# A change to a kernel

A Trainium2 kernel in raw Bass. Each change is traced through the code before it is run; then its result is given, and at the end why.

## The inputs

From the reference program:

~~~python
D_MODEL = 1024
BATCH = 1
SEQ = 512
DEPTH = 2
D_MLSTM = D_MODEL
N_MLSTM_HEADS = 4
MLSTM_HEAD_DIM = D_MLSTM // N_MLSTM_HEADS
D_CONV = D_MODEL
N_CONV_GROUPS = 8
D_MIX = D_MLSTM + D_CONV
D_IN_PROJ = 2 * D_MLSTM + 2 * D_CONV
MLSTM_CONV_K = 4
CONFORMER_CONV_K = 31
CHUNK = 128
D_FF = 4 * D_MODEL
N_ADA = 6
EPS = 1e-6
DEPTH_2 = 1
GRID_W = 64
CTX_LEN = 256
CONV_W = 1024
CONV_K = 3
N_HEADS = 16
HEAD_DIM = 64
ATTN_W = N_HEADS * HEAD_DIM
WIN_ROWS_MAX = 8
WIN_COLS = 16
ROPE_BASE = 10000.0
N_BRANCH = 2
IN_SIZES = [CONV_W] * 4 + [ATTN_W] * 4 + [D_MODEL] * N_BRANCH
IN_COLS = sum(IN_SIZES)
K_OFF = 4 * CONV_W + ATTN_W
V_END = 4 * CONV_W + 3 * ATTN_W
_drawn_inputs = setup_inputs
def setup_inputs(seed=0):
    out = dict(first_inputs(seed))
    for name, value in second_inputs(seed + 1).items():
        if name != "x":
            out[name + "_2"] = value
    return out
def setup_inputs(seed=0):
    import zlib
    import numpy as np
    out = dict(_drawn_inputs(seed))
    spreads = {}
    factors = {'b_conv_m': 4.333,
     'g_mh': 3.238,
     'b_dw': 3.922,
     'b_cn': 7.292,
     'conv_b_2': 8.0,
     'rpb_2': 8.0}
    for name, (base, spread) in spreads.items():
        noise = np.random.default_rng([zlib.crc32(name.encode()), seed]).standard_normal(out[name].shape)
        drawn = base * np.exp(spread * noise) if base else spread * noise
        out[name] = __import__('jax').numpy.asarray(drawn.astype(out[name].dtype))
    for name, factor in factors.items():
        out[name] = (out[name] * factor).astype(out[name].dtype)
    return out
~~~

## The kernel

This version passes the check below. Parts that the changes do not touch are left out, as marked.

~~~python
from collections import deque
from contextlib import ExitStack
import numpy as np
import concourse.bass as bass
from concourse import mybir
F32 = mybir.dt.float32
BF16 = mybir.dt.bfloat16
F32R = mybir.dt.float32r
ALU = mybir.AluOpType
ACT = mybir.ActivationFunctionType
AX = mybir.AxisListType
P = 128
D = 1024
T = 512
DT = D // P
DEPTH = 2
HEADS, HEAD_D = 4, 256
CONV_M, CONV_G = 4, 31
# ... lines 19 to 23 left out
ROWS = T // GRID
# ... lines 25 to 27 left out
CH_COLS = P // ROWS
N_CH = T // P
K_COLS = 32
K_START = [0, 8, 24, 32]
TOEP = 48
RPB_W = 64
# ... lines 34 to 36 left out
RAW, HL, PIECE = 4, 2, 1024
# ... lines 38 to 53 left out
    def mark(self, *key):
        self.count += self.step
        assert self.place.setdefault(key, self.count) == self.count, key
        return self.sem
    def at(self, *key):
        return self.sem, self.place.get(key, 0)
# ... lines 60 to 64 left out
    def wait_ge(self, sem, value):
        if isinstance(self.e, Dry):
            return
        assert value > 0, sem.name
        if self.seen.get(sem.name, 0) < value:
            self.seen[sem.name] = value
            self.engine.wait_ge(sem, value)
def block(key, src, is_split):
    src = src.rearrange("(k p) n -> p k n", p=P)
    return key, [[(0, PIECE, src[:, k:k + 2, :])] for k in (0, 2)], is_split
def by_vector(name, g):
    return name == "ada1" or name == "ada0" and g >= 10
def two_ranges(key, srcs):
    parts = [(256 * i, src.rearrange("(k p) n -> p k n", p=P)) for i, src in enumerate(srcs)]
    return key, [[(col, None, src[:, k:k + 2, :]) for col, src in parts] for k in (0, 2)], True
def weight_plan(A):
# ... lines 81 to 94 left out
    for l in range(DEPTH):
        rest = deque(gemv_blocks("ada0", A["w_ada"][0], 4, 10) if l == 0 else [])
        def some(n, of):
            return [of.popleft() for _ in range(min(n, len(of)))]
        w_in = A["w_in"][l]
        for pair in range(4):
            for kh in range(2):
                plan.append(two_ranges((f"glu{l}{pair}", 0, kh),
                                       [w_in[512 * kh:512 * kh + 512, col + 256 * pair:col + 256 * pair + 256]
                                        for col in (GLU_B, GLU_A)]))
                plan.extend(some(1, rest))
        for half in range(2):
            gemm_blocks(f"x_m{l}{half}", w_in, 0, DT, X_M + 512 * half, 1, some(2, rest))
# ... lines 108 to 119 left out
        for step in MLP_ORDER:
            q = int(step[-1])
            if step[:2] == "up":
                gemm_blocks(f"{step}_{l}", A["w_ff1"][l], 0, DT, q * 1024, 2, some(4, follow))
            else:
                gemm_blocks(f"{step}_{l}", A["w_ff2"][l], q * 1024, DT, 0, 2, some(4, follow))
# ... lines 126 to 129 left out
    for half in range(2):
        for key, col in (("z_a", 3072), ("b_gate", 0), ("c_gate", 1024), ("x_in", 2048)):
            gemm_blocks(f"{key}{half}", w2, 0, DT, col + 512 * half, 1)
    gemm_blocks("g_a", w2, 0, DT, 8192, 2)
# ... lines 134 to 141 stand in the diff
    order = [("taps", 3)]
    def add(what, i, *steps):
        order.extend((what, i, step) for step in steps)
    def norms(step, *tiles):
        for i in tiles:
# ... lines 147 to 150 left out
    order.append(("taps", 3))
# ... lines 152 to 178 left out
def build(nc, A, out):
    ctx = ExitStack()
    with ctx:
# ... lines 182 to 188 left out
        def at(name, slot, shape, dtype=F32, part=0):
            return nc.alloc_sbuf_tensor_at(name, shape, dtype, offset=base + int(slot * SLOT) + 4 * part)
# ... lines 191 to 216 left out
        mod = [column(48) for _ in range(DEPTH)]
        mod2, mod2c = column(24), column(16)
        s_mix, s_mlp, g_mixo, g_mlpo = ([column(8) for _ in range(DEPTH)] for _ in range(4))
# ... lines 220 to 225 left out
        tmpf = [at(f"tmp{i}", 92 + i, [P, T]) for i in range(8)]
        sq_ring, rstd, mod_tmp, ssum = tmpf[0:2], tmpf[2], tmpf[3:7], tmpf[7]
        h_hi = [at(f"h_hi{i}", 35 + i, [P, T], F32R) for i in range(DT)]
# ... lines 229 to 235 stand in the diff
        x_f = [at(f"x_m_f{i}", 96 + i, [P, T]) for i in range(3)]
        acc4 = [at(f"acc4_{i}", 92 + i, [P, T]) for i in range(4)]
# ... lines 238 to 245 left out
        a_hi = [at(f"a_hi{i}", 51, [P, T], F32R, part=(CONV_G + 1 + T) * i) for i in range(DT)]
        a_lo = [at(f"a_lo{i}", 24 + i, [P, T], F32R) for i in range(DT)]
        a_sq = [at(f"a_sq{i}", 60 + i, [P, T]) for i in range(2)]
        a_rstd = [at(f"a_rstd{i}", 62 + i, [P, T]) for i in range(2)]
        x_old = at("x_old", 60, [P, DT, T])
        gates_sb = at("gates", 75, [P, T])
        row_t, row_lf, row_ones = (at(n, s, [4, T]) for n, s in (("row_t", 96), ("row_lf", 97), ("row_ones", 98)))
        row_negm, row_em = at("row_negm", 100, [4, T]), at("row_em", 75, [4, T])
        row_b, row_c = at("row_b", 101, [4, T]), at("row_c", 102, [4, T])
        v_t2 = [at(f"v_t{i}", 69 + 3 * i, [P, N_CH, HEAD_D + 1]) for i in range(2)]
        y_t2 = [at(f"y_t{i}", 47 + 2 * i, [P, N_CH, HEAD_D]) for i in range(2)]
        pt2 = [[at(f"p_t{i}{j}", (96, 66)[i], [P, T - P * j], part=sum(T - P * n for n in range(j)))
                for j in range(N_CH)] for i in range(2)]
# ... lines 259 to 318 left out
        tap, tap_product, pool_tap = signal("vector_tap"), signal("tap_product"), signal("pool_tap")
# ... lines 320 to 323 left out
        gates_ready, lf_act, row_step, rows_ready = (signal(n) for n in ("gates_ready", "forget_log", "row_step",
                                                                         "rows_ready"))
# ... lines 326 to 368 left out
        class Banks:
# ... lines 370 to 382 left out
            def take(self, key, drained):
                i = self.oldest()
                if self.ends[i] is not None:
                    before, which = self.ends[i]
                    pe.wait_ge(*before.at(*which))
# ... lines 388 to 447 left out
        class Taps:
            def __init__(self, taps, do):
                self.taps, self.do, self.n, self.limit = taps, do, 0, 0
            def run(self, n):
                for _ in range(min(n, self.limit - self.n)):
                    self.do(*self.taps[self.n])
                    self.n += 1
        banks = Banks()
# ... lines 456 to 459 left out
        def half_of(bank, s):
# ... lines 461 to 463 left out
            pair = (*bank[:-1], n - n % 2, s)
# ... lines 465 to 468 left out
        def tensor_program():
# ... lines 470 to 544 left out
            def gemm_steps(key, group, kt, rhs, bank, drained, ctx_rhs=None, ctx_bank=None, ctx_drained=None,
                           late=False, by_pieces=False):
                tiles = [4 * group + m for m in range(4)]
                ps = [None if late else banks.take(bank(n), drained(n)) for n in tiles]
# ... lines 549 to 551 left out
                for kh in range(n_kh):
# ... lines 553 to 557 left out
                    for ks in [range(4)] if whole else [range(2), range(2, 4)]:
                        block_ready(blk, range(2) if whole else [ks[0] // 2])
                        for m in range(4):
                            for k in ks:
                                yield
                                if ps[m] is None:
                                    ps[m] = banks.take(bank(tiles[m]), drained(tiles[m]))
# ... lines 565 to 568 left out
                            if last_kh and k == 3:
                                mm.then_inc(full.mark(*bank(tiles[m])), 1)
# ... lines 571 to 595 left out
            def gemm(*args, **more):
                for _ in gemm_steps(*args, **more):
                    pass
            def h_tile(c):
                return lambda k, s=1: (h_hi[k][:, :], h_lo[k][:, :], h_ready.at(c, k, s))
            def columns_of_params(which, tiles):
# ... lines 602 to 606 left out
                m.then_inc(banks.close(("params", which)), 1)
# ... lines 608 to 652 left out
            def last_group(last, beside_b):
# ... lines 654 to 657 left out
                pair = [take_pairs(0), take_pairs(1) if n_kh > 2 else None]
# ... lines 659 to 683 left out
                for j in range(2):
                    kh = n_kh - 2 + j
                    blk = (key, 1, kh)
                    for m in range(4):
                        for do, *which in beside_b.get((j, m), ()):
                            do(*which)
                        for k in range(4):
                            mm = half(pair[1][m // 2][:, HALF[m % 2]], blk, m, k, rhs(4 * kh + k), 1,
# ... lines 692 to 699 left out
            def seam(c, last, c2, first, beside=None):
# ... lines 701 to 709 left out
                for j in range(2):
                    blk = (key, 0, j)
                    feed.drop(blk)
                    for k in range(4):
                        block_ready(blk, [k // 2])
                        for m in range(4):
                            if (j, k, m) in beside_a:
                                do, *which = beside_a[j, k, m]
                                do(*which)
# ... lines 719 to 738 left out
            def head(l, hd, step):
# ... lines 740 to 752 left out
                elif step == 1:
# ... lines 754 to 764 left out
                elif step == 2:
                    ps = banks.take(("negm", l, hd), (negm_ready, (l, hd)))
                    pe.wait_ge(*rows_ready.at(l, "negm"))
                    pe.e.matmul(ps[:, :], sel, row_negm[:, :], start=True, stop=True).then_inc(
# ... lines 769 to 771 left out
                elif step == 3:
# ... lines 773 to 782 left out
                elif step == 4:
# ... lines 784 to 786 left out
                            pe.wait_ge(*y_normed.at(l, hd, i))
                            mt = pe.e.transpose(ps[:, i * P:(i + 1) * P], y_t2[r][:, i, m * P:(m + 1) * P], ident[:, :])
                        mt.then_inc(banks.close(("h_t", l, hd, m)), 1)
# ... lines 790 to 796 stand in the diff
                    ps = banks.take(("cn_var", l, i), (cn_ln, (l, i)))
                    pe.wait_ge(*cn_sq.at(l, i))
                    pe.e.matmul(ps[:, :], ones[:, :], a_sq[i % 2][:, :], start=True, stop=True).then_inc(
                        banks.close(("cn_var", l, i)), 1)
            def glu_bank(l, pair):
                return lambda n: ("glu_a", l, 2 * pair + n - 2) if n >= 2 else ("glu_b", l, 2 * pair + n)
            def glu_drained(l, pair):
                return lambda n: (conv_in, (l, 2 * pair + n - 2)) if n >= 2 else (glu_gate, (l, 2 * pair + n))
# ... lines 805 to 810 left out
            def layer(l):
                c = f"mix{l}"
                h = h_tile(c)
                for u in range(2):
                    banks.hold(("conv", l, u))
                for pair in range(1 if l else 0, 4):
                    gemm(f"glu{l}{pair}", 0, DT, h, glu_bank(l, pair), glu_drained(l, pair))
                for half in range(2):
                    gemm(f"x_m{l}{half}", 0, DT, h, lambda n: ("x_m", l, 4 * half + n),
# ... lines 820 to 849 left out
                for u in range(2):
                    banks.give_back(("conv", l, u), (tap, (l, 6 - u, CONV_G - 1)))
# ... lines 852 to 870 left out
                for j in range(N_CH):
                    m = pe.e.transpose(ps[:, 4 * j:4 * j + 4], row_em[:, j * P:(j + 1) * P], ident[0:4, 0:4])
# ... lines 873 to 879 left out
                for what, *which in order:
                    if what == "head":
                        head(l, *which)
                    elif what == "norm":
                        conv_norm(l, *which)
                    elif what == "out":
                        for _ in range(which[0]):
                            next(steps)
                for _ in steps:
# ... lines 889 to 897 left out
                for step in MLP_ORDER:
                    q = int(step[-1])
                    for g in range(1 if step == "up0" else 0, 1 if step == "down3" else 2):
                        if step[:2] == "up":
                            gemm(f"{step}_{l}", g, DT, h, lambda n: ("up", l, q, n), lambda n: (f_ready, (l, q, n)),
# ... lines 903 to 950 left out
            def tile_steps(key, group, rhs, bank, drained):
                feed.both(key, group)
                blocks = [(key, group, kh) for kh in range(2)]
                for part in GATE_PARTS[group]:
                    tiles = [4 * group + m for m in part]
                    ps = [banks.take(bank(n), drained(n)) for n in tiles]
                    for kh, blk in enumerate(blocks):
                        block_ready(blk)
                        for i, m in enumerate(part):
                            for k in range(4):
# ... lines 961 to 967 left out
                                if kh == 1 and k == 3:
                                    read_by[blk, 0] = read_by[blk, 1] = full, bank(tiles[i])
                                    mm.then_inc(banks.close(bank(tiles[i])), 1)
# ... lines 971 to 980 left out
            def second():
# ... lines 982 to 1015 left out
                def v_bank(n):
                    for half in range(2):
                        ps = banks.take(("v_t2", n, half), (v_ready, (n, half)))
                        pe.wait_ge(*v_copied.at(n, N_CH - 1))
                        for w in range(4):
                            i, rows_half = (4 * half + w) // 2, (4 * half + w) % 2
                            src = v_f[:, i, 4 * rows_half:4 * rows_half + 4, :].rearrange("p r c -> p (r c)")
# ... lines 1023 to 1103 left out
        def scalar_program():
            def feed_piece(key, n, piece, is_split, p):
                s = p % RAW
                if is_split:
# ... lines 1108 to 1112 left out
                    if b >= HL:
                        before, which = read_by[split_keys[b - HL], n]
                        act.wait_ge(*before.at(*which))
                    act.e.activation(w_hi[t][:, place], raw[s][:, 0:size], ACT.Copy).then_inc(w_hi_ready.mark(p), 1)
# ... lines 1117 to 1123 left out
            def row_copy(name, g):
# ... lines 1125 to 1127 left out
                act.e.activation(gemv_row[g % 2][:, :], banks.of["gemv", name, g][:, :], ACT.Copy).then_inc(
# ... lines 1129 to 1138 left out
            def gemm(key, group, kt, evac=None, pump=None):
                n_kh = kt // 4
                for kh in range(n_kh):
                    feed.need((key, group, kh))
                    for m in range(4):
                        if m == 1:
                            gemv_copy()
                        if kh == n_kh - 1 and m and evac:
                            evac(4 * group + m - 1)
                        if pump:
                            pump()
                if evac:
                    evac(4 * group + 3)
            def finish_rstd(key, bank, dst, s=None):
# ... lines 1153 to 1156 left out
                act.e.activation(dst, ps[:, cut], ACT.Ln, bias=eps_col, scale=1.0 / D).then_inc(rstd_ln.mark(*key), 1)
                act.wait_ge(*rstd_ln.at(*key))
                act.e.activation(dst, dst, ACT.Exp, scale=-0.5).then_inc(rstd_ready.mark(*key), 1)
# ... lines 1160 to 1225 left out
            def head(l, hd, step):
                r = hd % 2
                pt = pt2[r]
                if step == 0:
                    for jj in range(2):
# ... lines 1231 to 1234 left out
                        act.e.activation(v_t2[r][:, 2 * jj:2 * jj + 2, 0:HEAD_D],
                                         banks.of["v_t", l, hd, jj][:, :].rearrange("p (j n) -> p j n", j=2),
                                         ACT.Copy).then_inc(v_turned.mark(l, hd, jj), 1)
                elif step == 2:
# ... lines 1239 to 1244 left out
                    act.e.activation(negm_bc[:, :], banks.of["negm", l, hd][:, :], ACT.Copy).then_inc(
# ... lines 1246 to 1256 left out
                elif step == 3:
                    ln_exp_table()
                    for i in range(N_CH):
# ... lines 1260 to 1264 left out
                        act.e.activation(col[:, 2:3], col[:, 2:3], ACT.Exp, scale=-0.5).then_inc(
                            hv_scale.mark(l, hd, i), 1)
                elif step == 5:
                    for m in range(2):
                        n = 2 * hd + m
                        act.wait_ge(*hm_gated.at(l, hd, m))
                        act.e.activation(hm_hi[n][:, :], qkv[0, hd, m][:, :], ACT.Copy).then_inc(
                            hm_hi_ready.mark(l, n), 1)
            def conv_norm(l, i, step):
                p, acc, r = par[l], conv_acc[i][:, :], i % 2
# ... lines 1275 to 1278 left out
                elif step == 1:
# ... lines 1280 to 1283 left out
                    act.e.activation(a_rstd[r][:, :], banks.of["cn_var", l, i][:, :], ACT.Ln, bias=eps_col,
                                     scale=1.0 / P).then_inc(cn_ln.mark(l, i), 1)
                    act.wait_ge(*cn_ln.at(l, i))
                    act.e.activation(a_rstd[r][:, :], a_rstd[r][:, :], ACT.Exp, scale=-0.5).then_inc(
                        cn_rstd.mark(l, i), 1)
                else:
# ... lines 1290 to 1294 left out
                    act.e.activation(a_hi[i][:, :], acc, ACT.Copy).then_inc(a_hi_ready.mark(l, i), 1)
            def layer(l):
# ... lines 1297 to 1306 left out
                def pool_product(i, k):
                    w = p[:, W_DW + 8 * k + i:W_DW + 8 * k + i + 1]
                    src = a_pad[i][:, k:k + T]
                    if k == 0:
                        act.wait_ge(*conv_in.at(l, i))
                        act.wait_ge(*spilled.at(l))
                        act.wait_ge(*h_ready.at(c, DT - 1, 1))
# ... lines 1314 to 1322 stand in the diff
                    if n >= 4:
                        act.wait_ge(*conv_in.at(l, n - 4))
                    act.e.activation(sig_b[n % 4][:, :], banks.of["glu_b", l, n][:, :], ACT.Sigmoid).then_inc(
                        glu_gate.mark(l, n), 1)
                for pair in range(4):
# ... lines 1328 to 1336 stand in the diff
                    act.wait_ge(*full.at("x_m", l, n))
                    if n >= 3:
                        act.wait_ge(*conv4.at(l, n - 3, 0))
                        act.wait_ge(*xm_lo_ready.at(l, n - 3))
                    if n >= 4:
                        act.wait_ge(*full.at("qkv", l, 1, 1, 1))
                    ps = banks.of["x_m", l, n]
                    act.e.activation(xm[j][0][:, :], ps[:, :], ACT.Copy).then_inc(xm_hi_ready.mark(l, n), 1)
                    act.e.activation(x_f[r][:, :], ps[:, :], ACT.Copy).then_inc(xm_f.mark(l, n), 1)
                    if n >= 4:
                        act.wait_ge(*xc_ready.at(l, n - 4))
                    w = p[:, W_CONV_M + 8 * (CONV_M - 1) + n:W_CONV_M + 8 * (CONV_M - 1) + n + 1]
                    act.e.activation(acc4[j][:, :], ps[:, :], ACT.Copy, scale=w).then_inc(conv4_first.mark(l, n), 1)
                    waiting.append(n)
                def silu_xc(keep):
                    while len(waiting) > keep:
                        n = waiting.pop(0)
                        j = n % 4
                        acc = acc4[j][:, :]
                        act.wait_ge(*conv4.at(l, n, 0))
                        act.e.activation(acc, acc, ACT.Silu, bias=p[:, B_CONV_M + n:B_CONV_M + n + 1]).then_inc(
                            xc_act.mark(l, n), 1)
                        act.wait_ge(*xc_act.at(l, n))
                        if n >= 4:
                            act.wait_ge(*full.at("qkv", l, 1, 1, 1))
                        act.e.activation(xc[j][0][:, :], acc, ACT.Copy).then_inc(xc_hi_ready.mark(l, n), 1)
                def z(n):
                    act.wait_ge(*full.at("z", l, n))
                    act.wait_ge(*conv_in.at(l, 7))
                    if n >= 4:
# ... lines 1367 to 1377 stand in the diff
                        for s in (2, 0, 1):
                            act.wait_ge(*full.at("qkv", l, s, hd, 1))
                            act.e.activation(qkv[s, hd, 1][:, :], banks.of["qkv", l, s, hd, 1][:, :],
                                             ACT.Copy).then_inc(qkv_act.mark(l, s, hd, 1), 1)
                        taps.run(2)
                taps.run(1)
# ... lines 1384 to 1398 left out
                act.e.activation(row_t[:, :], row_t[:, :], ACT.Exp, scale=-1.0).then_inc(lf_act.mark(l, 1), 1)
# ... lines 1400 to 1405 left out
                act.e.activation(row_em[:, :], row_em[:, :], ACT.Exp, scale=-1.0).then_inc(em_ready.mark(l), 1)
                def w_out(n, s=None):
# ... lines 1408 to 1412 left out
                    act.e.activation(y[n][:, cut], ps, ACT.Copy).then_inc(
# ... lines 1414 to 1416 left out
                for what, *which in order:
                    if what == "head":
                        head(l, *which)
                    elif what == "norm":
                        conv_norm(l, *which)
                    elif what == "taps":
                        taps.run(which[0])
# ... lines 1424 to 1444 left out
                def down_evac(q, n):
                    if q == 0:
                        act.wait_ge(*full.at("down", l, q, n))
                        act.wait_ge(*x_new.at(f"mix{l}", DT - 1, 1))
                        act.e.activation(y[n][:, :], banks.of["down", l, q, n][:, :], ACT.Copy).then_inc(
                            y_copied.mark(c, n, 1), 1)
                    elif q == 3:
# ... lines 1452 to 1457 left out
                for step in MLP_ORDER:
                    q = int(step[-1])
                    for g in range(1 if step == "up0" else 0, 1 if step == "down3" else 2):
                        gemm(f"{step}_{l}", g, DT,
                             (lambda n: up_evac(q, n)) if step[:2] == "up" else (lambda n: down_evac(q, n)))
                if l < DEPTH - 1:
                    seam(c, f"down3_{l}", 2, y_square, f"mix{l + 1}", f"glu{l + 1}0", mod[l + 1][:, 0:8])
# ... lines 1465 to 1481 left out
            def attention_turn(u):
                for t in range(2):
# ... lines 1484 to 1486 left out
                    act.e.activation(prt[2 * (u % 2) + t][:, :], banks.of["turn", u, t][:, :], ACT.Copy).then_inc(
                        p_turned.mark(u, t), 1)
            def second():
                act.wait_ge(*h_ready.at("second", DT - 1, 1))
                act.e.dma_start(x_spill, x_all[:, :, :]).then_inc(spilled.mark("second"), 16)
                def rope_in(key, scale):
                    def evac(n):
# ... lines 1494 to 1497 left out
                        act.e.activation(raw_t[n % 3][:, :], banks.of[key, n][:, :], ACT.Copy, scale=scale).then_inc(
# ... lines 1499 to 1504 left out
                for f in range(1, DT, 2):
                    act.wait_ge(*full.at("ctx_t", f))
                    act.e.activation(c_f[f][:, :], banks.of["ctx_t", f][:, 0:CTX], ACT.Copy).then_inc(
# ... lines 1508 to 1523 left out
                for g in range(2):
                    gemm("k2", g, DT, k_evac)
                    for u in (2 * g, 2 * g + 1):
                        act.wait_ge(*full.at("kc", u))
                        act.e.activation(kc[:, 2 * u:2 * u + 2, :],
                                         banks.of["kc", u][:, :].rearrange("p (a t) -> p a t", a=2),
                                         ACT.Copy).then_inc(kc_ready.mark(u), 1)
                def v_evac(n):
# ... lines 1532 to 1535 left out
                    for i in range(N_CH):
                        act.e.activation(v_f[:, i, :, :], grid[:, :, K_START[i]:K_START[i] + K_COLS],
                                         ACT.Copy).then_inc(v_copied.mark(n, i), 1)
                    if n % 2:
# ... lines 1540 to 1543 left out
                        act.e.activation(vc_f[u % 2][:, :], banks.of["vc", u][:, :], ACT.Copy).then_inc(
# ... lines 1545 to 1547 left out
                def gb_copy(n):
# ... lines 1549 to 1552 left out
                    act.e.activation(sgb[n][:, :], banks.of["g_b", n][:, :], ACT.Copy).then_inc(gb_copied.mark(n), 1)
# ... lines 1554 to 1578 left out
                def zb_evac(n):
# ... lines 1580 to 1586 left out
                    act.e.activation(zo[n][0][:, :], sg[r][:, :], ACT.Copy).then_inc(zo_hi_ready.mark(n), 1)
# ... lines 1588 to 1603 left out
                def cg_evac(n):
# ... lines 1605 to 1607 left out
                    act.e.activation(cg[n % 4][:, :], banks.of["c_gate", n][:, :], ACT.Copy).then_inc(
                        cg_ready.mark(n), 1)
                waiting = []
                def cv_hi(keep):
                    while len(waiting) > keep:
                        n = waiting.pop(0)
                        act.wait_ge(*conv3.at(n, "gated"))
                        act.e.activation(cv[n][0][:, :], ac[n % 4][:, :], ACT.Copy).then_inc(cv_hi_ready.mark(n), 1)
# ... lines 1616 to 1626 left out
                def merge(n):
                    act.wait_ge(*merge_step.at(n, "add"))
                    act.wait_ge(*full.at("g_a", DT - 1))
                    act.e.activation(h_hi[n][:, :], yb[n][:, :], ACT.Copy).then_inc(merged_hi.mark(n), 1)
                for g in range(2):
                    gemm("w_out_conv", g, DT, merge)
                def y2_evac(n, s=None):
# ... lines 1634 to 1638 left out
                    act.e.activation(y2[n][:, cut], ps, ACT.Copy).then_inc(y2_copied.mark(n, i), 1)
                    act.wait_ge(*y2_copied.at(n, i))
                    square_of("second", n, y2[n], s)
                def out_copy(j):
                    act.wait_ge(*full.at("out", j, 1))
                    act.e.activation(y_tok[:, j, 512:1024], banks.of["out", j, 1][:, :], ACT.Copy).then_inc(
# ... lines 1645 to 1663 left out
            for f in range(1, DT, 2):
                act.wait_ge(*full.at("x_t", f))
                act.e.activation(x[f], banks.of["x_t", f][:, :], ACT.Copy).then_inc(x_odd.mark(f), 1)
# ... lines 1667 to 1678 left out
        def vector_program():
            gemv, products, made, due = Gemv(), Gemv(), Gemv(), Gemv()
            rows = []
            def gemv_products():
                for name, g, kh, p in products.take():
                    l = 0 if (name, g) in parts_of[0] else 1
                    acc = banks.of["gemv_sum", l][:, :]
                    for n in range(4):
                        r, i = (p + n // 2) % RAW, 4 * kh + n
                        src = raw[r][:, 512 * (n % 2):512 * (n % 2) + 512]
# ... lines 1689 to 1695 left out
                        if i == 0 and (name, g) == parts_of[l][0]:
                            before, which = banks.before["gemv_sum", l]
                            dve.wait_ge(*before.at(*which))
# ... lines 1699 to 1738 left out
            def gemm(key, group, kt, evac=None, pump=None):
                n_kh = kt // 4
                for kh in range(n_kh):
                    feed.need((key, group, kh))
                    gemv_products()
                    for m in range(4):
                        if kh == n_kh - 1 and m and evac:
                            evac(4 * group + m - 1)
                        if pump:
                            pump(kh)
                if evac:
                    evac(4 * group + 3)
                late_add()
# ... lines 1752 to 1786 left out
            def residual(c, tiles, ready, g, old, half=None):
                cut, i = (slice(0, T), 1) if half is None else (HALF[half], half)
                root = (rstd if half is None else banks.of["sum_square", c])[:, cut]
                def add_old(n):
                    dve.wait_ge(*res_prod.at(c, n, i))
                    dve.e.tensor_tensor(x[n][:, cut], old(n)[:, cut], tiles[n][:, cut], ALU.add).then_inc(
# ... lines 1793 to 1795 left out
                for n in range(DT):
                    dve.wait_ge(*ready(n, 1 if n < 4 else i))
                    dve.e.scalar_tensor_tensor(tiles[n][:, cut], tiles[n][:, cut], g[:, n:n + 1], root, ALU.mult,
# ... lines 1799 to 1828 left out
            def head(l, hd, step):
# ... lines 1830 to 1838 left out
                elif step == 3:
# ... lines 1840 to 1846 left out
                    for i in range(N_CH):
# ... lines 1848 to 1854 left out
                        elif hd:
# ... lines 1856 to 1871 left out
                elif step == 5:
# ... lines 1873 to 1879 left out
            def conv_norm(l, i, step):
                p, acc = par[l], conv_acc[i][:, :]
# ... lines 1882 to 1885 left out
                elif step == 1:
# ... lines 1887 to 1889 left out
            def layer(l):
# ... lines 1891 to 1895 left out
                for i in range(DT):
                    dve.e.memset(a_pad[i][:, 0:CONV_G - 1], 0.0).then_inc(pad_ready.mark(l, i), 1)
                def vector_tap(i, k):
                    w = p[:, W_DW + 8 * k + i:W_DW + 8 * k + i + 1]
# ... lines 1900 to 1909 stand in the diff
                        dve.wait_ge(*tap.at(l, i, k - 1))
                        last = k == CONV_G - 1
                        if last:
                            dve.wait_ge(*spilled.at(l))
                        m = dve.e.scalar_tensor_tensor(conv_acc[i][:, :] if last else acc, src, w, acc, ALU.mult, ALU.add)
                    m.then_inc(tap.mark(l, i, k), 1)
                taps = Taps(VECTOR_TAPS, vector_tap)
                def glu_a(n):
# ... lines 1918 to 1920 left out
                    dve.e.tensor_tensor(a_pad[n][:, CONV_G - 1:], banks.of["glu_a", l, n][:, :], sig_b[n % 4][:, :],
                                        ALU.mult).then_inc(conv_in.mark(l, n), 1)
                for pair in range(4):
                    if l and pair == 0:
                        glu_a(0)
                        glu_a(1)
# ... lines 1927 to 1933 stand in the diff
                    dve.wait_ge(*conv4_first.at(l, n))
                    for k in range(CONV_M - 2, -1, -1):
                        w = p[:, W_CONV_M + 8 * k + n:W_CONV_M + 8 * k + n + 1]
                        back = CONV_M - 1 - k
                        if back > 1:
                            dve.wait_ge(*conv4.at(l, n, k + 1))
                        dve.e.scalar_tensor_tensor(acc[:, back:], xf[:, 0:T - back], w, acc[:, back:], ALU.mult,
                                                   ALU.add).then_inc(conv4.mark(l, n, k), 1)
                def beside_x(kh):
                    taps.run(3 - 2 * kh)
                def beside_z(kh):
                    taps.run(4)
                for half in range(2):
                    gemm(f"x_m{l}{half}", 0, DT, lambda n: x_m(4 * half + n), beside_x)
                    gemm(f"z{l}{half}", 0, DT, None, beside_z)
                    for hd in (2 * half, 2 * half + 1):
# ... lines 1950 to 1954 left out
                        taps.run(6)
                taps.run(len(VECTOR_TAPS))
# ... lines 1957 to 1978 left out
                dve.e.tensor_scalar(row_negm[:, :], row_t[:, :], -1.0, None, ALU.mult).then_inc(
                    rows_ready.mark(l, "negm"), 1)
                dve.e.tensor_tensor(row_em[:, :], row_b[:, :], row_t[:, :], ALU.add).then_inc(row_step.mark(l, "em"), 1)
# ... lines 1982 to 1985 left out
                for what, *which in order:
                    if what == "head":
                        head(l, *which)
                    elif what == "norm":
                        conv_norm(l, *which)
# ... lines 1991 to 2018 left out
                for step in MLP_ORDER:
                    q = int(step[-1])
                    for g in range(1 if step == "up0" else 0, 1 if step == "down3" else 2):
                        gemm(f"{step}_{l}", g, DT,
                             (lambda n: up_evac(q, n)) if step[:2] == "up" else (lambda n: down_evac(q, n)))
                gate_columns(g_mlpo[l], p[:, G_POST_MLP:G_POST_MLP + 8], mod[l][:, 40:48], c)
                if l < DEPTH - 1:
                    c2, first, s2, sh = f"mix{l + 1}", f"glu{l + 1}0", s_mix[l + 1], mod[l + 1][:, 0:8]
# ... lines 2027 to 2077 left out
            def second():
# ... lines 2079 to 2109 left out
                def q_and_context(m):
                    dve.wait_ge(*rstd_ready.at("ctx"))
                    dve.wait_ge(*col_step.latest())
                    pair = (2 * m - 8, 2 * m - 7)
# ... lines 2114 to 2242 left out
            for which, dst in ((2, par2), (0, par[0]), (1, par[1])):
                dve.wait_ge(*full.at("params", which))
                dve.e.tensor_copy(dst[:, :], banks.of["params", which][:, 0:dst.shape[1]]).then_inc(
                    params_ready.mark(which), 1)
# ... lines 2247 to 2256 left out
        def pool_program():
            def feed_piece(key, n, piece, is_split, p):
# ... lines 2259 to 2261 left out
                size = sum(part[1] or PIECE // 2 for part in piece)
# ... lines 2263 to 2267 left out
            def gemm(key, group, kt, evac=None, pump=None):
                n_kh = kt // 4
                for kh in range(n_kh):
                    feed.need((key, group, kh))
                    for m in range(4):
                        if kh == n_kh - 1 and m and evac:
                            evac(4 * group + m - 1)
                        if pump:
                            pump()
                if evac:
                    evac(4 * group + 3)
# ... lines 2279 to 2310 left out
            def layer(l):
                c = f"mix{l}"
                def pool_add(i, k):
                    if k == 0:
                        return
# ... lines 2316 to 2327 stand in the diff
                        n = waiting.pop(0)
                        hi, lo = xc[n % 4]
# ... lines 2330 to 2335 stand in the diff
                def x_m(n):
                    hi, lo = xm[n % 4]
                    pool.wait_ge(*xm_hi_ready.at(l, n))
                    pool.wait_ge(*xm_f.at(l, n))
                    pool.e.tensor_tensor(lo[:, :], x_f[n % 3][:, :], hi[:, :].bitcast(F32), ALU.subtract).then_inc(
# ... lines 2341 to 2347 stand in the diff
                        taps.run(2)
                taps.run(1)
                feed.prefetch()
                def head(hd, step):
# ... lines 2352 to 2358 left out
                    elif step == 5:
# ... lines 2360 to 2365 left out
                for what, *which in order:
                    if what == "head":
                        head(*which)
                    elif what == "taps":
                        taps.run(which[0])
                    elif what == "norm" and which[1] == 2:
                        i = which[0]
                        pool.wait_ge(*a_hi_ready.at(l, i))
                        pool.e.tensor_tensor(a_lo[i][:, :], conv_acc[i][:, :], a_hi[i][:, :].bitcast(F32),
# ... lines 2375 to 2378 left out
                for step in MLP_ORDER:
                    for g in range(1 if step == "up0" else 0, 1 if step == "down3" else 2):
                        gemm(f"{step}_{l}", g, DT, (lambda n: add_square(c, n)) if step == "down3" else None)
                if l < DEPTH - 1:
                    seam(c, f"down3_{l}", 2, f"mix{l + 1}", f"glu{l + 1}0")
                else:
                    seam(c, f"down3_{l}", 2, "second", "q2")
            def second():
# ... lines 2387 to 2409 left out
                def make_bias(e2, v):
                    for t in range(2):
# ... lines 2412 to 2417 left out
                        src = toep[t][:, ::-1, end - K_COLS + 1:end + 1][:, :, ::-1]
                        pool.e.tensor_tensor(bias[t][:, v, :].rearrange("p (k b) -> p k b", k=ROWS), src,
# ... lines 2420 to 2435 left out
                for _ in range(24):
# ... lines 2437 to 2442 left out
                for _ in filler:
# ... lines 2444 to 2482 left out
        def sync_program():
            issued = [0]
            every = [piece for _, pieces, _ in plan for piece in pieces]
            def issue(limit):
                while issued[0] < min(limit, len(every)):
# ... lines 2488 to 2492 left out
                    for n, (off, size, src) in enumerate(parts):
# ... lines 2494 to 2497 left out
                        sp.e.dma_start(dst, src).then_inc(
# ... lines 2499 to 2503 left out
            def gemm(key, group, kt):
                for kh in range(kt // 4):
                    feed.need((key, group, kh))
            def load_toeplitz(hd):
# ... lines 2508 to 2511 left out
                for qr in range(ROWS):
                    src = bass.AP(t.tensor, (hd * (2 * ROWS - 1) + qr) * RPB_W, [[1, CH_COLS], [RPB_W, ROWS], [1, TOEP]])
                    sp.e.dma_start(toep[r][CH_COLS * qr:CH_COLS * (qr + 1), :, :], src).then_inc(
# ... lines 2515 to 2627 left out
    half = A_DIM // 2
# ... lines 2629 to 2658 left out
~~~

## The check

Each version is built for the chip and then run in the instruction-level simulator with its race detector on. The run must end, and the outputs must be finite and agree with the reference within bounds. A version can fail by a data race, a semaphore race, a deadlock, NaN or inf, wrong values, a read of memory that it has not written, or a refusal by the build. The simulator fills memory that was never written with NaN and refuses most reads of bytes that still belong to an earlier tile. The race detector takes semaphore waits and drains, with what follows from them, as order. Queue order serves between TensorE's matmuls and transposes, except in the row-tile case below; on another engine it does not order a compute instruction's write after an earlier compute instruction's read, whatever the distance. It also counts as data races, when nothing orders them, two engines on one PSUM bank and 32-partition quadrant, reads included; two matmuls from different row tiles of one tiling mode into one bank and quadrant; and two Pool instructions in which different Q7 cores both read or both write the same 16 partitions, the cores being counted from each operand's start partition. A wait on an engine's compute instruction covers its earlier compute instructions. Most reads of SBUF or PSUM bytes last written under another tensor's name are refused, padding included.

## Change 1, to the kernel above

~~~diff
--- before.py
+++ after.py
@@ -134,8 +134,11 @@
     gemm_blocks("w_out_conv", A["w_out_conv_2"][0], 0, DT, 0, 2)
     gemm_blocks("w_o", A["w_o_2"][0], 0, DT, 0, 2)
     return plan
-VECTOR_TAPS = [(i, k) for tiles in ((0, 1), (2, 3), (4, 5), (6,)) for k in range(CONV_G) for i in tiles]
-POOL_TAPS = [(7, k) for k in range(CONV_G)]
+VECTOR_TILES, POOL_TILES = ((0,), (2, 3), (4, 5), (6,)), (1, 7)
+VECTOR_TAPS = [(i, k) for tiles in VECTOR_TILES for k in range(CONV_G) for i in tiles]
+POOL_TAPS = [(i, k) for i in POOL_TILES for k in range(CONV_G)]
+def taps_of(taps, pair):
+    return sum(i < 2 * (pair + 1) for i, _ in taps)
 def gate_step(u):
     return u % 4 < 3 if u < 10 else 14 <= u < 30
 def mixer_order():
@@ -229,7 +232,7 @@
         h_lo = [at(f"h_lo{i}", 43 + i, [P, T], F32R) for i in range(DT)]
         a_pad = [at(f"a_pad{i}", 51, [P, CONV_G - 1 + T], part=(CONV_G + 1 + T) * i) for i in range(DT)]
         conv_acc = [at(f"conv_acc{i}", 24 + i, [P, T]) for i in range(DT)]
-        tap_prod = at("tap_product", 99, [P, T])
+        tap_prod = [at(f"tap_product{i}", 99 + i, [P, T]) for i in range(2)]
         sig_b = [at(f"sig_b{i}", 88 + i, [P, T]) for i in range(4)]
         xm = [(at(f"xm_hi{i}", 60 + i, [P, T], F32R), at(f"xm_lo{i}", 64 + i, [P, T], F32R)) for i in range(4)]
         xc = [(at(f"xc_hi{i}", 68 + i, [P, T], F32R), at(f"xc_lo{i}", 72 + i, [P, T], F32R)) for i in range(4)]
@@ -790,7 +793,7 @@
             def conv_norm(l, i, step):
                 if step == 0:
                     ps = banks.take(("cn_mean", l, i), (cn_mid, (l, i)))
-                    pe.wait_ge(*((pool_tap if i == 7 else tap).at(l, i, CONV_G - 1)))
+                    pe.wait_ge(*((pool_tap if i in POOL_TILES else tap).at(l, i, CONV_G - 1)))
                     pe.e.matmul(ps[:, :], ones[:, :], conv_acc[i][:, :], start=True, stop=True).then_inc(
                         banks.close(("cn_mean", l, i)), 1)
                 elif step == 1:
@@ -1314,9 +1317,11 @@
                         act.e.activation(conv_acc[i][:, :], src, ACT.Identity, scale=w,
                                          bias=p[:, B_DW + i:B_DW + i + 1]).then_inc(tap_product.mark(l, i, k), 1)
                         return
-                    if k > 1:
-                        act.wait_ge(*pool_tap.at(l, i, k - 1))
-                    act.e.activation(tap_prod[:, :], src, ACT.Copy, scale=w).then_inc(tap_product.mark(l, i, k), 1)
+                    if k > 2:
+                        act.wait_ge(*pool_tap.at(l, i, k - 2))
+                    elif i != POOL_TILES[0]:
+                        act.wait_ge(*pool_tap.at(l, POOL_TILES[0], CONV_G - 1))
+                    act.e.activation(tap_prod[k % 2][:, :], src, ACT.Copy, scale=w).then_inc(tap_product.mark(l, i, k), 1)
                 taps = Taps(POOL_TAPS, pool_product)
                 def glu_b(n):
                     act.wait_ge(*full.at("glu_b", l, n))
@@ -1328,9 +1333,10 @@
                     if l and pair == 0:
                         glu_b(0)
                         glu_b(1)
-                        continue
-                    gemm(f"glu{l}{pair}", 0, DT, lambda n: glu_b(2 * pair + n) if n < 2 else None)
-                taps.limit = len(POOL_TAPS)
+                    else:
+                        gemm(f"glu{l}{pair}", 0, DT, lambda n: glu_b(2 * pair + n) if n < 2 else None,
+                             lambda: taps.run(1))
+                    taps.limit = taps_of(POOL_TAPS, pair)
                 waiting = []
                 def x_m(n):
                     j, r = n % 4, n % 3
@@ -1367,11 +1373,14 @@
                         act.wait_ge(*xc_ready.at(l, n))
                     act.e.activation(sig_z[n][:, :], banks.of["z", l, n][:, :], ACT.Sigmoid).then_inc(
                         z_gate.mark(l, n), 1)
+                def beside_x():
+                    taps.run(1)
+                    silu_xc(1)
                 def beside_z():
                     taps.run(1)
                     silu_xc(0)
                 for half in range(2):
-                    gemm(f"x_m{l}{half}", 0, DT, lambda n: x_m(4 * half + n), lambda: silu_xc(1))
+                    gemm(f"x_m{l}{half}", 0, DT, lambda n: x_m(4 * half + n), beside_x)
                     gemm(f"z{l}{half}", 0, DT, lambda n: z(4 * half + n), beside_z)
                     for hd in (2 * half, 2 * half + 1):
                         feed.need((f"qkv{l}", hd, 0))
@@ -1900,10 +1909,10 @@
                     src, acc = a_pad[i][:, k:k + T], banks.of["conv", l, i % 2][:, :]
                     if k == 0:
                         dve.wait_ge(*conv_in.at(l, i))
-                        if i >= 2:
+                        if i >= 2 and i - 2 not in POOL_TILES:
                             dve.wait_ge(*tap.at(l, i - 2, CONV_G - 1))
-                        elif banks.before["conv", l, i]:
-                            before, which = banks.before["conv", l, i]
+                        elif banks.before["conv", l, i % 2]:
+                            before, which = banks.before["conv", l, i % 2]
                             dve.wait_ge(*before.at(*which))
                         m = dve.e.tensor_scalar(acc, src, w, p[:, B_DW + i:B_DW + i + 1], ALU.mult, ALU.add)
                     else:
@@ -1927,7 +1936,7 @@
                     else:
                         gemm(f"glu{l}{pair}", 0, DT, lambda n: glu_a(2 * pair + n - 2) if n >= 2 else None,
                              lambda kh: taps.run(4))
-                    taps.limit = min(2 * CONV_G * (pair + 1), len(VECTOR_TAPS))
+                    taps.limit = taps_of(VECTOR_TAPS, pair)
                 def x_m(n):
                     xf, acc = x_f[n % 3][:, :], acc4[n % 4][:, :]
                     dve.wait_ge(*xm_f.at(l, n))
@@ -2316,12 +2325,13 @@
                     pool.wait_ge(*tap_product.at(l, i, k))
                     if k > 1:
                         pool.wait_ge(*pool_tap.at(l, i, k - 1))
-                    pool.e.tensor_tensor(conv_acc[i][:, :], conv_acc[i][:, :], tap_prod[:, :], ALU.add).then_inc(
+                    pool.e.tensor_tensor(conv_acc[i][:, :], conv_acc[i][:, :], tap_prod[k % 2][:, :], ALU.add).then_inc(
                         pool_tap.mark(l, i, k), 1)
                 taps = Taps(POOL_TAPS, pool_add)
-                for pair in range(1 if l else 0, 4):
-                    gemm(f"glu{l}{pair}", 0, DT)
-                taps.limit = len(POOL_TAPS)
+                for pair in range(4):
+                    if not l or pair:
+                        gemm(f"glu{l}{pair}", 0, DT, None, lambda: taps.run(1))
+                    taps.limit = taps_of(POOL_TAPS, pair)
                 waiting = []
                 def xc_low(keep):
                     while len(waiting) > keep:
@@ -2330,6 +2340,9 @@
                         pool.wait_ge(*xc_hi_ready.at(l, n))
                         pool.e.tensor_tensor(lo[:, :], acc4[n % 4][:, :], hi[:, :].bitcast(F32), ALU.subtract).then_inc(
                             xc_ready.mark(l, n), 1)
+                def beside_x():
+                    taps.run(1)
+                    xc_low(1)
                 def beside_z():
                     taps.run(1)
                     xc_low(0)
@@ -2341,7 +2354,7 @@
                         xm_lo_ready.mark(l, n), 1)
                     waiting.append(n)
                 for half in range(2):
-                    gemm(f"x_m{l}{half}", 0, DT, lambda n: x_m(4 * half + n), lambda: xc_low(1))
+                    gemm(f"x_m{l}{half}", 0, DT, lambda n: x_m(4 * half + n), beside_x)
                     gemm(f"z{l}{half}", 0, DT, None, beside_z)
                     for hd in (2 * half, 2 * half + 1):
                         feed.need((f"qkv{l}", hd, 0))
~~~

### Trace

1. Hunks in order.
   - Plan: Vector tiles become (0), (2,3), (4,5), (6). Pool tiles become 1 and 7. `taps_of` counts the taps whose tile is below 2(pair+1).
   - Allocation: `tap_prod` becomes two [P,T] tiles at slots 99 and 100.
   - TensorE `conv_norm`: `pool_tap` is chosen for tiles 1 and 7.
   - ScalarE: `pool_product` waits on k-2 or on the previous tile's end; writes alternate by k%2; taps also run in the glu and x_m gemms.
   - VectorE: tap 0 looks up the bank's earlier user by i%2; the limit uses `taps_of`.
   - Pool: `pool_add` reads the alternating tile, and the pumps match ScalarE's.

2. Are limits and prefixes right? VECTOR_TAPS has 6·31 = 186 entries with tiles rising group by group. Limits are 31 (pair 0), 93 (pair 1), 155 (pair 2), 186 (pair 3). Every counted tap is a prefix. POOL_TAPS has 62 entries: 31 for pairs 0 to 2, then 62. Tile 1's input comes from pair 0 and tile 7's from pair 3, so no tap is admitted before its `conv_in` has a producer.

3. Do ScalarE and Pool do all 62? A gemm with kt=8 has two kh of four m, so 8 pumps. Pair 0 has limit 0 while it runs; for l=1 it runs no gemm here. Pairs 1 to 3 give 24 taps. x_m0 gives 32, z0 40, heads 0 and 1 give 44, x_m1 52, z1 60, head 2 reaches 62. Later runs, `("taps", 3)` among them, are clipped by `limit - n`. The old count, 16+8+1+3+3 = 31, agrees with the old total. Both engines finish.

4. Does the two-slot ring hold? k=1 writes slot 99+1, k=2 slot 99, k=3 slot 99+1 after `pool_tap.at(l, i, 1)`. A middle trip, k=16, waits for 14, which read tile 0. The last, k=30, waits for 28, also tile 0. k=29 waits for 27. For tile 7, k=1 and k=2 take the `elif` and wait for `pool_tap(l, 1, 30)`, which covers Pool's earlier read at k=29. For tile 1, k=1 has no wait beyond k=0's; its tile was last touched in the previous layer, and k=0 waits on `h_ready.at(c, DT - 1, 1)`, which follows that layer's results. This closes.

5. The accumulator. ScalarE k=0 writes `conv_acc[i]`. Pool k=0 returns, and k=1 waits for `tap_product(k=1)`, which covers ScalarE's k=0. From k=2 Pool waits on its own previous add, so the read after write across a Pool instruction is guarded by semaphore. `tensor_tensor` on Pool with three SBUF operands is legal. ScalarE reads `a_pad[i]`; VectorE's pad memset precedes its `conv_in` mark, so one wait covers both.

6. Could starting early overwrite live data? `conv_acc[1]` is slot 25. k=0 waits for `conv_in`, `spilled` and `h_ready` of the last tile, in program order before every later tap. Slot 99 was `ssum` (tmp 7); its read leads to rstd and then h, so `h_ready` follows it.

7. Deadlock? ScalarE at tap j needs Pool's j-2 within a tile; Pool's j needs ScalarE's j. The pumps sit at equal positions, with `evac` before pump on both, and the tap first in both `beside_x` bodies. At x_m(3) ScalarE waits `xm_lo_ready(l, 0)`, which Pool issues at m=1 of the same kh=1, behind taps that ScalarE has already issued. `silu_xc` waits on VectorE's conv4, and VectorE's taps need no Pool tap. `conv_in(l, 1)` comes from pair 0, finished without any Pool tap; `conv_in(l, 7)` precedes the tap at x_m0's eighth pump. The cross-tile wait at (7,1) is for an add two positions earlier. No cycle.

8. PSUM. Tile 0 takes bank 0 and tile 2 waits for `tap(l, 0, 30)`. Tile 3 has i-2 = 1, in POOL_TILES, so it falls to `banks.before["conv", l, 1]`, the correct held bank. Tiles 4, 5 and 6 wait for 2, 3 and 4. TensorE gives back bank 0 after `tap(l, 6, 30)` and bank 1 after `tap(l, 5, 30)`. Both are still the last users.

9. Tile 1 downstream. TensorE's mean waits for `pool_tap(l, 1, 30)`, following every ScalarE product of tile 1. The later in-place work and the `a_hi[1]` write over `a_pad[1]` hang on that mean, so ScalarE's own write after read is ordered through semaphores. `a_lo[1]` uses slot 25 as before, on Pool after `a_hi_ready`.

10. Slot 100 is also `row_negm`, [4,T], which VectorE writes with `tensor_scalar(row_negm, row_t, ...)`. The last product in slot 100 is (7,29), read by Pool. Is that read ordered before the write? ScalarE's k=30 waits only for add 28, so the ScalarE chain through `lf_act` proves just that. By step 3 taps (7,29) and (7,30) are run at head 2. Pool then does `feed.need` for head 3's block. TensorE's head 3 product waits for that block's low part; if Pool splits it there, the wait covers both adds, and ScalarE's copy of `full("qkv", l, s, 3, 1)` carries the order to the row work. If `need` works a block ahead, the link is missing. Its body is left out. The separate `feed.prefetch()` after the taps suggests that `need` stops at its own block.

11. The reverse direction: layer 1's (1,1) writes slot 100 after layer 0's TensorE reads of `row_negm`. Those feed the heads, the residual, the MLP and finally h, so `h_ready` orders it. Other users of slot 100 in left-out allocations cannot be settled from the printed lines.

12. Weighing. The ring, limits, banks and tile 1's waits all close. The riskiest new access is VectorE's `row_negm` write over Pool's read of `tap_prod[1]` at (7,29); the line that closes it is Pool's `feed.need` for head 3 after `taps.run(2)` of head 2, carried through TensorE. A miss there would be a data race. The forecast is a pass, with that alias as the reserve.

Verdict before the run: it passes the check (chance of passing: 70 in 100).

### Result

The version failed with a data race.

~~~text
RaceCondition: Single-core race (core 0)
WRITE(row_negm_230) without proper synchronization with prior op READ(tap_product1_128) which is Pool instruction #137, but this WRITE is only synchronized with Pool instructions through #136.
Prior Instruction I-21546 :  PL TensorTensor wait:S[pool_tap]>=58 out=[dt.float32@conv_acc7_126_set:[[512, 128], [1, 512]]] in=[dt.float32@conv_acc7_126_set:[[512, 128], [1, 512]], dt.float32@tap_product1_128_set:[[512, 128], [1, 512]]] op=AluOpType.add  update:S[pool_tap]++1
Current Instruction I-17340 : DVE TensorScalarPtr wait:S[row_step]>=6 out=[dt.float32@row_negm_230_set:[[512, 4], [1, 512]]] in=[dt.float32@row_t_227_set:[[512, 4], [1, 512]], -1] op0=AluOpType.mult reverse0=False op1=AluOpType.bypass reverse1=False apply_transpose=False is_tensor_scalar_addr=False is_scalar_tensor_tensor=False is_tensor_tensor_scan=False negate_second_output=False  update:S[rows_ready]++1
~~~

## Trying a fix

Step 10: the READ waits for `S[pool_tap]>=58`, so it is add (7,29), Pool #137, in layer 0; the WRITE of `row_negm`, also in slot 100, covers Pool through #136. The second tile in slot 100 set it off; VectorE must wait for Pool's last tap.

~~~diff
--- before.py
+++ after.py
@@ -1986,4 +1986,5 @@
                     row_step.mark(l, "m"), 1)
                 dve.wait_ge(*row_step.latest())
+                dve.wait_ge(*pool_tap.at(l, POOL_TILES[-1], CONV_G - 1))
                 dve.e.tensor_scalar(row_negm[:, :], row_t[:, :], -1.0, None, ALU.mult).then_inc(
                     rows_ready.mark(l, "negm"), 1)
~~~

Each Pool tile makes 30 marks, so layer 0's wait is for 60, past the faulting read's 59. Pool and ScalarE reach (7,30) at head 2, before the row work, and no printed tap needs a row value, so a deadlock is unlikely. The same line serves layer 1. The remaining risk is another user of slot 100, or an early write of `conv_acc[1]`, in left-out lines that this race hid. Chance of passing: 84 in 100.

The patched version passed the check.

The pass confirms that VectorE's write of `row_negm` needed an order behind Pool's tap reads, and that the wait closes no cycle; the patched version was not run on a chip. It cures the fault. Waiting for add (7,30) is one add more than slot 100 needs, since that add reads slot 99; `CONV_G - 2` would name the last read. It gives up any overlap of that write with add (7,30), which the rule would allow; the order behind add (7,29) is needed.

## Why change 1 failed

The message and the stated check give the rule: a write must be ordered after an earlier read of the same bytes on another engine. Before the change the one product tile sat in slot 99 and never met `row_negm`. The Trainium skill's architecture overview calls unsynchronised access to the same memory a real hazard; a chip could feed wrong values into `conv_acc7`, and whether its timing would do so is not run.

The trace in hindsight. Steps 10 and 12 went wrong. Step 10 had the pair, slot, tap and reach of the ScalarE chain, then supposed that Pool's `feed.need` for head 3 would be followed by a split that TensorE waits for. Step 12 turned that condition into "the line that closes it", although step 10 had shown no such line. The message contradicts it.

The printed code pointed to the race. The only printed waits on `pool_tap` are ScalarE's k-2 and cross-tile waits, Pool's own k-1 wait, and TensorE's wait in `conv_norm`, which runs from `order` after the row writes. Pool's own wait at k=30 covers add 29 only on Pool; none of them carries it to VectorE before `row_negm`. A named alias with only an assumed order should have decided the forecast.

The recounts in steps 2 to 4 hold: limits 31, 93, 155, 186, then 62 Pool taps, with (7,29) run at head 2.

To carry over. When a product buffer becomes a ring of two with a k-2 wait, the producer's last wait leaves the final reads uncovered. List every tensor at the added slot, and find the wait, or the chain of waits, that orders its next write after the last read; where that chain runs through lines that are left out, count the order as unproven.
